# A change to a kernel

A Trainium2 kernel in raw Bass. Each change is traced through the code before it is run; then its result is given, and at the end why.

## The inputs

From the reference program:

~~~python
D_MODEL = 1024
BATCH = 1
SEQ = 1024
DEPTH = 1
DEC_BATCH = 1
DEC_SEQ = 32
PAST_LEN = 512
CHUNK = 64
NORM_EPS = 1e-6
ML_HEADS = 4
ML_HEAD_DIM = 128
ML_WIDTH = ML_HEADS * ML_HEAD_DIM
SWA_HEADS = 8
SWA_KV_HEADS = 2
SWA_GROUP = SWA_HEADS // SWA_KV_HEADS
SWA_HEAD_DIM = 64
SWA_WIDTH = SWA_HEADS * SWA_HEAD_DIM
SWA_KV_WIDTH = SWA_KV_HEADS * SWA_HEAD_DIM
WINDOW = 128
WINDOW_CHUNKS = WINDOW // CHUNK
ROPE_THETA = 500000.0
ROPE_DIM = SWA_HEAD_DIM // 4
MIX_WIDTH = ML_WIDTH + SWA_WIDTH
IN_SPLITS = (ML_WIDTH, 2 * ML_WIDTH, 3 * ML_WIDTH, 4 * ML_WIDTH, 4 * ML_WIDTH + ML_HEADS, 4 * ML_WIDTH + 2 * ML_HEADS, 4 * ML_WIDTH + 2 * ML_HEADS + SWA_WIDTH, 4 * ML_WIDTH + 2 * ML_HEADS + SWA_WIDTH + SWA_KV_WIDTH)
IN_COLS = 4 * ML_WIDTH + 2 * ML_HEADS + SWA_WIDTH + 2 * SWA_KV_WIDTH
PEER_HEADS = 8
N_KEYS = 128
N_EXPERTS = N_KEYS * N_KEYS
PEER_TOPK = 16
PEER_KEY_DIM = 256
PEER_HALF = PEER_KEY_DIM // 2
PEER_BLOCK = 128
~~~

The reference program's inputs, by name, type and shape:

~~~text
x_prompt: float32 [1, 1024, 1024]
x_sample: float32 [1, 32, 1024]
cache_swa_k: float32 [1, 1, 128, 2, 64]
cache_swa_v: float32 [1, 1, 128, 2, 64]
state_mlstm_c: float32 [1, 1, 4, 128, 128]
state_mlstm_n: float32 [1, 1, 4, 128]
state_mlstm_m: float32 [1, 1, 4]
norm_mix_w: float32 [1, 1024]
w_in: float32 [1, 1024, 2824]
mlstm_if_bias: float32 [1, 8]
mlstm_norm_w: float32 [1, 512]
swa_sinks: float32 [1, 8]
w_out: float32 [1, 1024, 1024]
norm_ffn_w: float32 [1, 1024]
peer_w_q: float32 [1, 1024, 2048]
peer_sub_keys_1: float32 [1, 128, 128]
peer_sub_keys_2: float32 [1, 128, 128]
peer_u: float32 [1, 16384, 1024]
peer_v: float32 [1, 16384, 1024]
norm_final_w: float32 [1024]
~~~

## The kernel

This version passes the check below. Parts that the changes do not touch are left out, as marked.

~~~python
from contextlib import ExitStack
import concourse.bass as bass
import numpy as np
from concourse import mybir
F32 = mybir.dt.float32
U32 = mybir.dt.uint32
I32 = mybir.dt.int32
ALU = mybir.AluOpType
ACT = mybir.ActivationFunctionType
AX = mybir.AxisListType
P = 128
D = 1024
DC = D // P
# ... lines 14 to 25 left out
PH, NK, TOPK = 8, 128, 16
QC = 2 * PH
EPS = 1e-6
BIG = 1e30
LOW = -3.0e38
TILES = 1 + SEQ // P
SAMPLE = TILES - 1
OFF_Q, OFF_K, OFF_O = 0, MW, 2 * MW
OFF_G = 3 * MW
OFF_SQ = OFF_G + 2 * MH
OFF_SK = OFF_SQ + QH * HD
OFF_SV = OFF_SK + KVH * HD
PJ = OFF_SV + KVH * HD
# ... lines 39 to 46 stand in the diff
ORDER = [0, 1, 2, 3, 5, 6, 7, SAMPLE, FIRST]
AT_S, AT_LAST = TILES - 2, TILES - 1
CHUNKS_AGAIN = [2, 5, 0, 1, 3, 4]
JOB_AT = [0, 4, 8, 12, 14]
PERIOD = 18
JOBS = len(JOB_AT)
TRANSPOSE_AT = {AGAIN - 1: FIRST, AGAIN + 2: FIRST + 1, AGAIN + 6: FIRST + 2, AGAIN + 10: FIRST + 3, AGAIN + 12: FIRST + 4}
RMS_AT = {AGAIN - 1: FIRST, AGAIN + 1: FIRST + 1, AGAIN + 5: FIRST + 2, AGAIN + 9: FIRST + 3, AGAIN + 11: FIRST + 4}
HT_AT = {AGAIN - 1: FIRST, AGAIN + 2: FIRST + 1, AGAIN + 6: FIRST + 2, AGAIN + 10: FIRST + 3, AGAIN + 12: FIRST + 4}
JOB_ACT = {0: 3, 1: 7, 2: 11, 3: 13, 4: 17}
SUM_PE, SUM_ACT = 14, 15
NORM_AT = {t + 2: m for t, m in RMS_AT.items()}
PE_AT = [("qk_transpose", 0, 5), ("gate_sums", 0, 11), ("spread_max", 0, 15), ("products", 0, 21), ("outer", 0, 25),
# ... lines 60 to 102 left out
def job_copied(q):
    p, i = divmod(q, JOBS)
# ... lines 105 to 123 left out
def program(nc, x_prompt, x_sample, cache_k, cache_v, st_c, st_n, st_m, norm_mix_w, w_in, if_bias, mnorm_w, sinks,
            w_out, norm_ffn_w, w_q, keys_1, keys_2, peer_u, peer_v, norm_final_w, rot_tab,
            y, kp, vp, cp, np_, mp, ks, vs, cs, ns, ms):
    xp_d = x_prompt.rearrange("a s d -> (a s) d")
    xs_d = x_sample.rearrange("a s d -> (a s) d")
    u_d = peer_u.rearrange("a e d -> (a e) d")
    v_d = peer_v.rearrange("a e d -> (a e) d")
    proj_d = nc.dram_tensor("proj_scratch", (TILES * P, COLS), F32, kind="Internal").ap()
    def x_rows(m):
        return xs_d if m == SAMPLE else xp_d[m * P:(m + 1) * P, :]
    def row0(m):
        return 0 if m == SAMPLE else (m + 1) * P
    with ExitStack() as ctx:
        def sb(name, shape, dt=F32):
            return ctx.enter_context(nc.sbuf_tensor(name, shape, dt))
        def sem(name):
# ... lines 140 to 148 stand in the diff
        reg = sb("reg", [P, 2052])
        qkT = reg[:, 0:1024].rearrange("p (h t) -> p h t", h=8)
        junk = reg[:, 512:1024].rearrange("p (h e) -> p h e", h=MH)
        dT = reg[:, 1024:1536].rearrange("p (h t) -> p h t", h=MH)
        num = reg[:, 1536:2052].rearrange("p (h e) -> p h e", h=MH)
        rows = reg[0:MH, 1536:1920].rearrange("p (a t) -> p a t", a=3)
        rt = reg[:, 1024:1024 + 4 * (QH + KVH) * ROT].rearrange("p (i h r) -> p i h r", i=4, r=ROT)
        qr = reg[:, 0:512].rearrange("p (j g d) -> p j g d", j=GRP, g=KVH)
        qTs = reg[:, 512:1024].rearrange("p (j t) -> p j t", j=GRP)
# ... lines 158 to 163 stand in the diff
        ct = sb("ct", [P, MH, 129])
        mb = sb("mb", [P, MH])
        mrow = sb("mrow", [MH, 1])
        ktw = sb("ktw", [P, 2 * P])
        vprev = sb("vprev", [P, P])
        sc = sb("sc", [P, QC, NK])
        rot = sb("rot", [P, 2 * ROT])
        g8 = sb("g8", [P, 8])
        gab = sb("gab", [P, 3, MH])
        lf = sb("lf", [P, 2, MH])
        acol = sb("acol", [P, MH])
        bsum = sb("bsum", [P, 8])
        ea = sb("ea", [P, 12])
# ... lines 177 to 181 left out
        nmw = sb("nmw", [P, DC])
# ... lines 183 to 197 left out
        wk = sb("wk", [P, 2, TOPK, SUB])
        part = sb("part", [P, 512])
# ... lines 200 to 202 left out
        rept = sb("rept", [P, SUB])
# ... lines 204 to 211 left out
        ffw = sb("ffw", [SUB + DC, P])
        kT = sb("kT", [P, 2, NK])
        epsc = sb("epsc", [P, 1])
        x1 = [ring[:, b, :] for b in range(2)]
        tail = DC * COLS
        hT1 = [a.rearrange("p (k t) -> p k t", k=DC) for a in (ring[:, 2, :], weights[:, tail:tail + D], ch[1][:, :], xt[1][:, :])]
        wout_first = [ring[:, 4 + 4 * b:8 + 4 * b, :].rearrange("p a d -> p (a d)").rearrange("p (k c) -> p k c", k=DC) for b in range(2)]
        wq_first = [ring[:, 4 + 2 * b:6 + 2 * b, :].rearrange("p a d -> p (a d)").rearrange("p (k c) -> p k c", k=DC) for b in range(4)]
        room = weights[:, DC * D + 2 * PH * 2 * NK:]
        wpiece = [room[:, 2048 * b:2048 * (b + 1)].rearrange("p (k c) -> p k c", k=4) for b in range(3)]
        hT1_again = [a.rearrange("p (k t) -> p k t", k=DC) for a in
                     (reg[:, 0:1024], room[:, 6144:7168], room[:, 7168:8192], room[:, 9216:9472], room[:, 8192:9216])]
        po_again = [room[:, 9472:9984], room[:, 9984:10496]]
        x1_again = [reg[:, 1024:2048], room[:, 10496:11520]]
# ... lines 226 to 232 stand in the diff
        nm8 = ch[1][0:DC, 3 * P:4 * P]
        mx = ctx.enter_context(nc.psum_tensor("mx", [P, 4, 512], F32))
        h2p = ctx.enter_context(nc.psum_tensor("h2p", [P, D], F32))
        acc = ctx.enter_context(nc.psum_tensor("acc", [P, D], F32))
        pbank = [acc[:, c % 2 * 512:c % 2 * 512 + PC[c][1]] for c in range(NC_)]
        unit_bank = [acc[:, 0:512], acc[:, 512:1024]]
        bcol, blast = mx[:, 0, 0:4], mx[:, 0, 4:8]
        gcol, glast = mx[:, 0, 8:12], mx[:, 0, 12:16]
        brow, arow = mx[0:MH, 0, 16:144], mx[0:MH, 0, 144:272]
        const_in, pool_const, const_ready = sem("const_in"), sem("pool_const"), sem("const_ready")
        nmw_in, keys_landed, nmw_transposed, nmw_ready = sem("nmw_in"), sem("keys_landed"), sem("nmw_transposed"), sem("nmw_ready")
        win_in, x1_in, x1_again_in = [sem(f"win_in{c}") for c in range(NC_)], [sem("x1_in0"), sem("x1_in1")], [sem("x1_again_in0"), sem("x1_again_in1")]
        rms1_ready, rinv1_ready, h1_transposed = sem("rms1_ready"), sem("rinv1_ready"), sem("h1_transposed")
        hT1_act, hT1_dve, chunk_ready = sem("hT1_act"), sem("hT1_dve"), sem("chunk_ready")
# ... lines 247 to 252 stand in the diff
        gates_ready, softplus_ready, lf_ready = sem("gates_ready"), sem("softplus_ready"), sem("lf_ready")
        qk_transposed, mqT_ready, mkT_ready = sem("qk_transposed"), sem("mqT_ready"), sem("mkT_ready")
        sums_ready, qk_ready, grow_ready = sem("sums_ready"), sem("qk_ready"), sem("grow_ready")
        gb_ready, dT_ready, exparg_ready, ex_ready = sem("gb_ready"), sem("dT_ready"), sem("exparg_ready"), sem("ex_ready")
        wT_ready, num_ready, inter_ready = sem("wT_ready"), sem("num_ready"), sem("inter_ready")
        den_ready, dc_ready, state_ready, mrms_ready = sem("den_ready"), sem("dc_ready"), sem("state_ready"), sem("mrms_ready")
        rope_ready, qr_ready, swa_transposed = sem("rope_ready"), sem("qr_ready"), sem("swa_transposed")
        sqT_ready, skT_ready, swa_scored = sem("sqT_ready"), sem("skT_ready"), sem("swa_scored")
        smarg_ready, probs_ready, probs_transposed = sem("smarg_ready"), sem("probs_ready"), sem("probs_transposed")
        pT_act, pT_dve, attn_ready, cat_ready = sem("pT_act"), sem("pT_dve"), sem("attn_ready"), sem("cat_ready")
        rows_transposed, t8_act, t8_dve = sem("rows_transposed"), sem("t8_act"), sem("t8_dve")
        mixed_ready, x2_ready, rms2_ready, h2_ready = sem("mixed_ready"), sem("x2_ready"), sem("rms2_ready"), sem("h2_ready")
        query_ready, qT_ready, keys_scored, sc_ready = sem("query_ready"), sem("qT_ready"), sem("keys_scored"), sem("sc_ready")
        stashed, summed, half_used = sem("stashed"), sem("summed"), sem("half_used")
        wpiece_in, po_again_out = [sem(f"wpiece_in{i}") for i in range(3)], [sem("po_again_out0"), sem("po_again_out1")]
        topk_done, h2p_set = sem("topk_done"), sem("h2p_set")
        u_in = [sem(f"u_in{i}") for i in range(NU)]
        v_in = [sem(f"v_in{i}") for i in range(NV)]
        u_free, v_free = sem("u_free"), sem("v_free")
        exp_ready, dots_done, gelu_ready, wk_ready = sem("exp_ready"), sem("dots_done"), sem("gelu_ready"), sem("wk_ready")
        part_ready, sub_ready, sub_out = sem("part_ready"), sem("sub_ready"), sem("sub_out")
        yrms_ready, y_ready, y_out = sem("yrms_ready"), sem("y_ready"), sem("y_out")
        fiw_set = sem("fiw_set")
        wout_first_in, wq_first_in = [sem(f"wout_first_in{i}") for i in range(2)], [sem(f"wq_first_in{i}") for i in range(4)]
        first_used, first_scored, first_kept = sem("first_used"), sem("first_scored"), sem("first_kept")
        outs_done, st_ready, st_copied, st_out = sem("outs_done"), sem("st_ready"), sem("st_copied"), sem("st_out")
        def copy_probs(eng, half, n):
            copy = eng.copy if half == 0 else eng.tensor_copy
            src = mx[:, 2 * half:2 * half + 2, :].rearrange("p b (h w t) -> p (b h) w t", h=2, w=2)
            dst = pT[:, 4 * half:4 * half + 4, :, :]
# ... lines 283 to 286 left out
        def _(sp):
# ... lines 288 to 299 left out
            def load_piece(i):
                c0, w = PC[CHUNKS_AGAIN[i // 2]]
                k0 = i % 2 * 4 * P
                sp.dma_start(wpiece[i % 3][:, :, 0:w], w_in[0, k0:k0 + 4 * P, c0:c0 + w].rearrange("(k p) c -> p k c", p=P)).then_inc(wpiece_in[i % 3], 16)
# ... lines 304 to 308 left out
            def load_p(m):
# ... lines 310 to 316 left out
                sp.dma_start(pj[0:n, 0:OFF_O], proj_d[r:r + n, 0:2 * MW]).then_inc(p_in, 16)
                sp.dma_start(vx[0:n, :, 0:MD], proj_d[r:r + n, 2 * MW:3 * MW].rearrange("t (h e) -> t h e", h=MH)).then_inc(p_in, 16)
                sp.dma_start(pj[0:n, OFF_O:PJ], proj_d[r:r + n, 3 * MW:COLS]).then_inc(p_in, 16)
# ... lines 320 to 328 left out
            def store_state(c, n_, m_, count):
                sp.wait_ge(st_copied, count)
                sp.dma_start(c[0, 0].rearrange("h e d -> e h d"), ch[count - 1][:, 0:MW].rearrange("e (h d) -> e h d", h=MH)).then_inc(st_out, 16)
                sp.dma_start(n_[0, 0], ch[count - 1][0:MH, 512:640]).then_inc(st_out, 16)
                sp.dma_start(m_[0, 0].rearrange("(h a) -> h a", a=1), mrow[:, :]).then_inc(st_out, 16)
            def store_unit(n):
                c, m = UNITS[n]
                sp.wait_ge(chunk_dve if n % 2 else chunk_act, 3 + n // 2 + 1)
                (c0, w), b = PC[c], UNIT_PO[n]
                sp.dma_start(proj_d[row0(m):row0(m) + P, c0:c0 + w], po[b][:, 0:w]).then_inc(proj_out[b], 16)
            def load_win(c):
                c0, w = PC[c]
                sp.dma_start(win_s[c], w_in[0, :, c0:c0 + w].rearrange("(k p) c -> p k c", p=P)).then_inc(win_in[c], 16)
            def load_wq(k):
                sp.dma_start(wq_s[:, k:k + 2, :], w_q[0, k * P:(k + 2) * P, :].rearrange("(k p) c -> p k c", p=P)).then_inc(wq_in, 16)
            def load_wout_first(b):
                sp.dma_start(wout_first[b], w_out[0, :, b * 512:b * 512 + 512].rearrange("(k p) c -> p k c", p=P)).then_inc(wout_first_in[b], 16)
# ... lines 346 to 352 stand in the diff
                for i in range(2):
                    load_piece(i)
                load_x1_again(FIRST + 1)
                load_p(FIRST)
                load_piece(2)
                for p in range(NC_):
                    for i in range(JOBS - 1):
                        if p == 0 and i < 3:
                            load_x1_again(FIRST + 2 + i)
                        store_again(p, i)
                    if p + 1 < NC_:
                        sp.wait_ge(half_used, p + 1)
                        load_piece(2 * p + 3)
                    sp.wait_ge(chunk_ready, NC_ * FIRST + JOBS * (p + 1))
# ... lines 367 to 383 left out
            sp.dma_start(ffw[0:DC, :], norm_ffn_w[0].rearrange("(k c) -> k c", c=P)).then_inc(const_in, 16)
            sp.dma_start(ffw[SUB:SUB + DC, :], norm_final_w.rearrange("(k c) -> k c", c=P)).then_inc(const_in, 16)
# ... lines 386 to 404 left out
            sp.wait_ge(mixed_ready, 1)
# ... lines 406 to 414 left out
            sp.wait_ge(query_ready, 2)
            load_wq_first(7)
            for n in range(BEHIND + 1, BEHIND + 3):
                store_unit(n)
            for b in range(10):
                sp.wait_ge(proj_out[b], stored(b, BEHIND + 3))
            load_p(1)
            for n in range(BEHIND + 3, len(UNITS)):
                store_unit(n)
                if UNITS[n][1] == FIRST - 1:
                    sp.wait_ge(chunk_ready, NC_ + n + 1)
                    load_wq(2 * (UNITS[n][0] - 2))
# ... lines 427 to 432 stand in the diff
                if m == SAMPLE:
                    sp.wait_ge(rope_ready, SAMPLE)
                    sp.dma_start(kp[0, 0].rearrange("s g d -> s (g d)"), pj[:, OFF_SK:OFF_SV]).then_inc(outs_done, 16)
                    sp.dma_start(vp[0, 0].rearrange("s g d -> s (g d)"), pj[:, OFF_SV:PJ]).then_inc(outs_done, 16)
                    store_state(cp, np_, mp, 1)
                    sp.wait_ge(st_out, 16 * 3)
                    sp.dma_start(ch[0][:, 0:MW].rearrange("e (h d) -> e h d", h=MH), st_c[0, 0].rearrange("h e d -> e h d")).then_inc(state_in, 16)
                    sp.dma_start(ch[0][0:MH, 512:640], st_n[0, 0]).then_inc(state_in, 16)
                    sp.dma_start(ch[0][:, 640:768], cache_k[0, 0].rearrange("s g d -> s (g d)")).then_inc(state_in, 16)
                    sp.dma_start(vprev[:, :], cache_v[0, 0].rearrange("s g d -> s (g d)")).then_inc(state_in, 16)
                    sp.dma_start(mb[:, :], st_m[0, 0].partition_broadcast(P)).then_inc(state_in, 16)
# ... lines 444 to 449 stand in the diff
            sp.dma_start(ks[0, 0, WIN - DEC:WIN].rearrange("s g d -> s (g d)"), pj[0:DEC, OFF_SK:OFF_SV]).then_inc(outs_done, 16)
            sp.dma_start(vs[0, 0, WIN - DEC:WIN].rearrange("s g d -> s (g d)"), pj[0:DEC, OFF_SV:PJ]).then_inc(outs_done, 16)
            store_state(cs, ns, ms, 2)
            store_y(TILES - 2)
            store_y(TILES - 1)
            sp.wait_ge(st_out, 16 * 6)
            sp.wait_ge(outs_done, 16 * 6)
            sp.wait_ge(y_out, 16 * TILES)
        @block.gpsimd
        def _(pool):
            for t, v in ((ident, 0.0), (triu, 1.0), (dmask, 0.0), (ones, 1.0), (wmask, 0.0), (ea, 0.0)):
                pool.memset(t[:], v)
            pool.iota(iota_i[:, :], [[1, TOPK]], base=0, channel_multiplier=0)
            pool.drain()
            pool.affine_select(out=ident[:, :], in_=ident[:, :], compare_op=ALU.not_equal, fill=1.0, base=0,
                               pattern=[[-1, P]], channel_multiplier=1)
            for t, fill in ((triu, 0.0), (dmask, BIG)):
                pool.affine_select(out=t[:, :], in_=t[:, :], compare_op=ALU.is_ge, fill=fill, base=0,
                                   pattern=[[1, P]], channel_multiplier=-1)
            pool.memset(wmask[:, 0:2], -BIG)
            pool.memset(wmask[0:CHUNK, 3:4], -BIG)
            pool.drain().then_inc(pool_const, 1)
            def gather_u(g, k):
                n = TOPK * g + k
                if k == 0:
# ... lines 475 to 492 stand in the diff
            for g in range(GROUPS):
                for k in range(TOPK):
                    if g + 1 < GROUPS:
                        gather_u(g + 1, k)
                    gather_v(g, k)
        @block.scalar
        def _(act):
            S = nc.scalar
            def rms1(m):
                a, b = m if m < FIRST else m - FIRST, m % 2
                if m < FIRST:
                    act.wait_ge(x1_in[b], 16 * (m // 2 + 1))
# ... lines 505 to 514 left out
                S.activation(nr1[:, a, 1:2], nr1[:, a, 0:1], ACT.Sqrt, scale=1.0 / D, bias=epsc[:, 0:1])
                act.drain().then_inc(rms1_ready, 1)
            def hT1_copy(m):
# ... lines 518 to 520 left out
                to, src = (hT1[m], h2p[:, 0:512]) if m < FIRST else (hT1_again[m - FIRST], mx[:, 0, :])
# ... lines 522 to 547 left out
            def sum_copy(p):
# ... lines 549 to 551 left out
                S.copy(po_again[1][0:SUB, 0:w], mx[0:SUB, 1, 0:w])
                act.drain().then_inc(chunk_act, 1)
            def unit_copy(n):
# ... lines 555 to 559 left out
                S.activation(po[b][:, 0:PC[c][1]], unit_bank[n % 2][:, 0:PC[c][1]], ACT.Copy, scale=nr1[:, m, 2:3])
# ... lines 561 to 578 left out
            def copy_state_out(count):
                act.wait_ge(st_ready, count)
                S.copy(ch[count - 1][:, 0:MW], mx[:, 0, :])
                S.copy(ch[count - 1][0:MH, 512:640], mx[0:MH, 1, 0:P])
                act.drain().then_inc(st_copied, 1)
            def mix(s, i, m):
# ... lines 585 to 609 left out
                elif s == "squares":
# ... lines 611 to 615 left out
                    S.activation(pj[0:n, OFF_O:OFF_G], pj[0:n, OFF_O:OFF_G], ACT.Sigmoid)
                    act.drain().then_inc(mrms_ready, 1)
                elif s == "order_heads":
                    act.wait_ge(rope_ready, m + 1)
                    S.activation(qr[0:n], pj[0:n, OFF_SQ:OFF_SK].rearrange("p (g j d) -> p j g d", g=KVH, j=GRP), ACT.Copy, scale=HD ** -0.5)
# ... lines 621 to 637 left out
                elif s in ("cat_copy", "h2_copy"):
                    second = int(s == "h2_copy")
                    act.wait_ge(rows_transposed, 2 * m + 1 + second)
                    S.copy(t8[:, 4:8, 0:n], mx[:, 1, :].rearrange("p (k t) -> p k t", k=4)[:, :, 0:n])
                    act.drain().then_inc(t8_act, 1)
                elif s == "norm_root":
                    act.wait_ge(x2_ready, m + 1)
                    S.activation(ch[m % 2][0:n, :], xt[m % 2][0:n, :], ACT.Square, accum_out=nr[0:n, 0:1])
                    act.drain()
                    S.activation(nr[0:n, 1:2], nr[0:n, 0:1], ACT.Sqrt, scale=1.0 / D, bias=epsc[0:n, 0:1])
                    act.drain().then_inc(rms2_ready, 1)
                elif s == "query_copy" and m == SAMPLE:
# ... lines 650 to 653 left out
                    elif i == 2:
                        act.wait_ge(query_ready, 4 * m + 2)
                        S.copy(qT[:, :, 0:n].rearrange("p (b c) t -> p b c t", b=4), mx[:, :, 0:4 * SUB].rearrange("p b (c t) -> p b c t", c=4))
# ... lines 657 to 691 left out
            def gather_parts(q):
                s = q % 4
                other = slice((s + 2) % 4 * SUB, (s + 2) % 4 * SUB + SUB)
# ... lines 695 to 698 left out
                S.copy(part[other, :], acc[other, 512:])
                act.drain().then_inc(part_ready, 1)
            def square_rows(q):
                m, s = q // 4, q % 4
                act.wait_ge(sub_out, q + 1)
                if s == 3 or m == SAMPLE:
# ... lines 705 to 707 left out
                    S.activation(part[0:n, :], xt[m % 2][0:n, 0:512], ACT.Square, scale=D ** -0.5, accum_out=yr[0:n, 0:1])
                    act.drain()
                    S.activation(yr[0:n, 3:4], yr[0:n, 0:1], ACT.Identity, bias=epsc[0:n, 0:1])
                    S.activation(part[0:n, :], xt[m % 2][0:n, 512:], ACT.Square, scale=D ** -0.5, accum_out=yr[0:n, 4:5])
# ... lines 712 to 763 left out
        def _(dve):
# ... lines 765 to 770 left out
            for q in range(P // SUB):
                r = slice(q * SUB, (q + 1) * SUB)
# ... lines 773 to 781 left out
            def hT1_copy(m):
                n = rows_of(ORDER[m])
                dve.wait_ge(h1_transposed, m + 1)
                V.tensor_tensor(hT1[m][:, 4:8, 0:n], h2p[:, 512:].rearrange("p (k t) -> p k t", k=4)[:, :, 0:n], bc(nmw[:, 4:8].unsqueeze(2), P, 4, n), ALU.mult)
                dve.drain().then_inc(hT1_dve, 1)
            def chunk_copy(c):
                dve.wait_ge(chunk_ready, c + 1)
                V.tensor_scalar(first[c], pbank[c], nr1[:, 0, 2:3], None, ALU.mult)
                dve.drain().then_inc(chunk_dve, 1)
            def unit_copy(n):
# ... lines 792 to 795 left out
                V.tensor_scalar(po[b][:, 0:PC[c][1]], unit_bank[n % 2][:, 0:PC[c][1]], nr1[:, m, 2:3], None, ALU.mult)
                dve.drain().then_inc(chunk_dve, 1)
            def set_nmw():
                dve.wait_ge(nmw_transposed, 1)
                V.tensor_copy(nmw[:, :], mx[:, 2, 0:DC])
# ... lines 801 to 828 left out
            def mix(s, i, m):
                n = rows_of(m)
                if s == "gates":
# ... lines 832 to 838 left out
                    V.tensor_tensor(g8[0:n, :], pj[0:n, OFF_G:OFF_SQ], bias8[0:n, :], ALU.add)
                    dve.drain()
                    V.scalar_tensor_tensor(gab[0:n, 0, :], g8[0:n, 4:8], -1.0, g8[0:n, 4:8], ALU.mult, ALU.max)
                    dve.drain().then_inc(gates_ready, 1)
                elif s == "qk_copy":
# ... lines 844 to 846 left out
                    V.tensor_scalar(lf[0:n, 1, :], lf[0:n, 0, :], -1.0, None, ALU.mult)
                    dve.drain().then_inc(lf_ready, 1)
                    dve.wait_ge(qk_transposed, m + 1)
                    V.tensor_scalar(qkT[:, 4:8, 0:n], mx[:, 3, :].rearrange("p (h t) -> p h t", h=4)[:, :, 0:n], MD ** -0.5, None, ALU.mult)
# ... lines 851 to 863 left out
                elif s == "decay_args":
                    dve.wait_ge(gb_ready, m + 1)
                    V.tensor_tensor(ea[0:n, 0:4], mb[0:n, :], gcol[0:n, :], ALU.subtract)
                    V.scalar_tensor_tensor(ea[0:n, 4:8], gcol[0:n, :], -1.0, bsum[0:n, 0:4], ALU.mult, ALU.subtract)
# ... lines 868 to 871 left out
                elif s == "decay_weights":
                    dve.wait_ge(dT_ready, m + 1)
                    dve.wait_ge(qk_ready, m + 1)
                    pk = pj[0:n, OFF_K:OFF_O].rearrange("p (h d) -> p h d", h=MH)
                    V.scalar_tensor_tensor(pk, pk, MD ** -0.5, bc(dT[0:n, :, n - 1:n], n, MH, MD), ALU.mult, ALU.mult)
                    dve.drain()
                    V.tensor_tensor(dT[0:n, :, 0:n], mx[0:n, 2, :].rearrange("p (h t) -> p h t", h=MH)[:, :, 0:n], dT[0:n, :, 0:n], ALU.mult)
                    dve.drain().then_inc(wT_ready, 1)
                elif s == "mlstm_out":
# ... lines 881 to 886 left out
                    V.scalar_tensor_tensor(d4[0:n, 0, :], den, -1.0, den, ALU.mult, ALU.max)
# ... lines 888 to 892 left out
                elif s == "new_state":
                    dve.wait_ge(dc_ready, m + 1)
                    for h in range(MH):
                        V.scalar_tensor_tensor(ct[:, h, :], ct[:, h, :], ex[:, 8 + h:9 + h], mx[:, 2 + h // 2, h % 2 * 129:h % 2 * 129 + 129], ALU.mult, ALU.add)
                    dve.drain().then_inc(state_ready, 1)
                elif s == "rotate":
                    qk = pj[0:n, OFF_SQ:OFF_SV].rearrange("p (h d) -> p h d", d=HD)
# ... lines 900 to 902 left out
                    for j, (a, b) in enumerate(((xa, cos), (xb, sin), (xb, cos), (xa, sin))):
                        V.tensor_tensor(rt[0:n, j], a, b, ALU.mult)
# ... lines 905 to 908 left out
                elif s == "mlstm_cat":
# ... lines 910 to 912 left out
                    V.tensor_tensor(d4[0:n, 5, :], d4[0:n, 0, :], d4[0:n, 2, :], ALU.mult)
# ... lines 914 to 916 left out
                    for h in range(MH):
                        V.scalar_tensor_tensor(ch[m % 2][0:n, h * MD:(h + 1) * MD], num[0:n, h, 0:MD], d4[0:n, 5, h:h + 1],
                                               pj[0:n, OFF_O + h * MD:OFF_O + (h + 1) * MD], ALU.mult, ALU.mult)
# ... lines 920 to 927 left out
                elif s == "softmax_args":
# ... lines 929 to 931 left out
                    V.tensor_scalar(s8[0:n, 1, :], s8[0:n, 5, :], -1.0, None, ALU.mult)
# ... lines 933 to 943 left out
                elif s == "concat":
                    dve.wait_ge(attn_ready, m + 1)
                    V.tensor_tensor(ch[m % 2][0:n, MW:D].rearrange("p (h d) -> p h d", h=QH), mx[0:n, 0, :].rearrange("p (h d) -> p h d", h=QH),
                                    bc(s8[0:n, 5, :].unsqueeze(2), n, QH, HD), ALU.mult)
                    if m < SAMPLE - 1:
                        V.tensor_copy(ktw[:, 0:WIN], ktw[:, WIN:2 * WIN])
                        V.tensor_copy(vprev[:, :], pj[:, OFF_SV:PJ])
# ... lines 951 to 958 left out
                elif s == "cat_copy":
                    dve.wait_ge(rows_transposed, 2 * m + 1)
                    V.tensor_tensor(t8[:, 0:4, 0:n], mx[:, 0, :].rearrange("p (k t) -> p k t", k=4)[:, :, 0:n],
                                    bc(mnw[:, :].unsqueeze(2), P, MH, n), ALU.mult)
                    dve.drain().then_inc(t8_dve, 1)
                elif s == "h2_copy":
                    dve.wait_ge(rows_transposed, 2 * m + 2)
                    V.tensor_copy(t8[:, 0:4, 0:n], mx[:, 0, :].rearrange("p (k t) -> p k t", k=4)[:, :, 0:n])
                    dve.drain().then_inc(t8_dve, 1)
                elif s == "residual":
                    dve.wait_ge(mixed_ready, m + 1)
# ... lines 970 to 972 left out
                elif s == "normalise":
# ... lines 974 to 976 left out
                    V.scalar_tensor_tensor(ch[m % 2][0:n, :], xt[m % 2][0:n, :], nr[0:n, 2:3],
                                           mx[0:n, 0:2, :].rearrange("p b c -> p (b c)"), ALU.mult, ALU.mult)
                    dve.drain().then_inc(h2_ready, 1)
            def topk(g, stage):
# ... lines 981 to 1013 left out
                elif stage == 4:
                    V.max_index(sel[:, 0:8], tp[:, 0:8], cd)
                    V.tensor_scalar(ntop[:, g % 3:g % 3 + 1], tp[:, 0:1], -1.0, None, ALU.mult)
# ... lines 1017 to 1022 left out
                elif stage == 8:
# ... lines 1024 to 1028 left out
                    V.tensor_tensor(cand, cand, bc(i2f[:, 0, :].unsqueeze(1), P, TOPK, TOPK), ALU.mult)
                elif stage == 9:
# ... lines 1031 to 1034 left out
                    V.tensor_tensor(cand, cand, bc(i2f[:, 1, :].unsqueeze(1), P, TOPK, TOPK), ALU.mult)
                    dve.drain()
                    V.tensor_reduce(r2[:, 1, :], cand, AX.X, ALU.add)
                elif stage == 10:
                    V.scalar_tensor_tensor(idx[:, g % 4, :], r2[:, 0, :], float(NK), r2[:, 1, :], ALU.mult, ALU.add)
                    dve.drain().then_inc(topk_done, 1)
            def weigh(g):
# ... lines 1042 to 1045 left out
                V.scalar_tensor_tensor(coef[:, g % 2, :], gl[:, :], ez[:, 1:2], ew[:, :], ALU.mult, ALU.mult)
# ... lines 1047 to 1049 left out
                V.tensor_tensor(wk[:, g % 2, :, :], bc(rept[:, :].unsqueeze(1), P, TOPK, SUB), bc(coef[:, g % 2, :].unsqueeze(2), P, TOPK, SUB), ALU.mult)
                dve.drain().then_inc(wk_ready, 1)
            def add_rows(q):
                m, s = q // 4, q % 4
                r = slice(s * SUB, (s + 1) * SUB)
                dve.wait_ge(sub_ready, q + 1)
                V.tensor_tensor(xt[m % 2][r, :], xt[m % 2][r, :], acc[r, :], ALU.add)
                dve.drain().then_inc(sub_out, 1)
            def finish(m):
# ... lines 1059 to 1063 left out
                V.scalar_tensor_tensor(xt[m % 2][0:n, :], xt[m % 2][0:n, :], yr[0:n, 2:3], mx[0:n, 2:4, :].rearrange("p b c -> p (b c)"), ALU.mult, ALU.mult)
# ... lines 1065 to 1072 left out
                    mix(s, i, 0)
                    if s == "normalise":
                        unit_copy(BEHIND)
            for stage in range(11):
                topk(0, stage)
            steps = by_slot(DVE_AT)
            for g in range(-1, GROUPS - 1):
                for k in range(TOPK):
                    t, n = TOPK * g + k, TOPK * (g + 1) + k
                    ahead = k == 0 and g % 2 and 0 < g < GROUPS - 3 and g != 8 * FIRST - 3
                    if ahead:
                        weigh(g)
                        topk(g + 3, 0)
# ... lines 1086 to 1092 stand in the diff
                    if k == (1 if AGAIN <= t < slot_of(FIRST, 0) and g % 2 == 0 else 0) and g >= 0 and not ahead:
                        weigh(g)
                    if t in UNIT_DVE:
                        unit_copy(UNIT_DVE[t])
                    if k == 6 and g > 0 and g % 2 == 0:
                        add_rows(g // 2 - 1)
                    if k == 14 and g == 8 * SAMPLE:
                        finish(SAMPLE - 1)
                    if g < 0:
                        if k <= 10:
                            topk(1, k)
                    elif g == 0:
                        for stage in (2 * k, 2 * k + 1):
# ... lines 1106 to 1123 left out
        def _(pe):
            T = nc.tensor
            def transpose1(m):
                n, b = rows_of(ORDER[m]), m % 2
                if m < FIRST:
                    pe.wait_ge(x1_in[b], 16 * (m // 2 + 1))
                    x, to = x1[b], [h2p[:, 0:512], h2p[:, 512:]]
# ... lines 1131 to 1138 left out
                for k in range(DC):
                    last = T.transpose(to[k // 4][:, k % 4 * P:k % 4 * P + n], x[0:n, k * P:(k + 1) * P], ident[0:n, 0:n])
                last.then_inc(h1_transposed, 1)
            def project(c):
# ... lines 1143 to 1148 left out
                for k in range(DC):
                    last = T.matmul(pbank[c], hT1[0][:, k, :], win_s[c][:, k, :], start=k == 0, stop=k == DC - 1)
                last.then_inc(chunk_ready, 1)
            def project_unit(n, halves=(0, 1)):
                c, m = UNITS[n]
                for half in halves:
                    if half == 0:
# ... lines 1156 to 1159 left out
                    for k in range(4 * half, 4 * half + 4):
                        last = T.matmul(unit_bank[n % 2][:, 0:PC[c][1]], hT1[m][:, k, :], win_s[c][:, k, :], start=k == 0, stop=k == DC - 1)
                    if half == 1:
                        last.then_inc(chunk_ready, 1)
            def job(p, i, half):
                c, q = CHUNKS_AGAIN[p], JOBS * p + i
                w, bank = PC[c][1], mx[:, 2 + q % 2, 0:PC[c][1]]
                if half == 0:
# ... lines 1168 to 1171 left out
                if i == 0:
                    n = 2 * p + half
                    pe.wait_ge(wpiece_in[n % 3], 16 * (n // 3 + 1))
                if i == AT_S - FIRST:
                    for a in range(2):
                        for j in range(4):
                            k = 2 * j + a
                            last = T.matmul(mx[j * SUB:(j + 1) * SUB, 2 + q % 2, 0:w], hT1_again[i][:, k, 0:SUB], wpiece[(2 * p + k // 4) % 3][:, k % 4, 0:w],
                                            start=a == 0, stop=a == 1)
                else:
                    for k in range(4):
                        last = T.matmul(bank, hT1_again[i][:, 4 * half + k, :], wpiece[(2 * p + half) % 3][:, k, 0:w], start=half + k == 0, stop=half == 1 and k == 3)
                if half == 1 or i == AT_S - FIRST:
# ... lines 1185 to 1187 left out
            def sum_parts(p):
                w = PC[CHUNKS_AGAIN[p]][1]
                pe.wait_ge(chunk_act, 3 * FIRST + 6 * p + 4)
                T.matmul(mx[0:SUB, 1, 0:w], rept[:, :], parts_s[:, 0:w], start=True, stop=True).then_inc(summed, 1)
# ... lines 1192 to 1203 left out
            def transpose_nmw():
                pe.wait_ge(nmw_in, 16)
                T.transpose(mx[:, 2, 0:DC], nm8, ident[0:DC, 0:DC]).then_inc(nmw_transposed, 1)
# ... lines 1207 to 1212 left out
            def transpose_state():
                pe.wait_ge(state_in, 16 * 6)
                for h in range(MH):
                    T.transpose(mx[:, 0, h * P:(h + 1) * P], ch[0][:, h * P:(h + 1) * P], ident[:, :])
                T.transpose(mx[:, 1, 0:MH], ch[0][0:MH, 512:640], ident[0:MH, 0:MH])
                T.transpose(mx[:, 2, 0:P], ch[0][:, 640:768], ident[:, :]).then_inc(stateT_ready, 1)
# ... lines 1219 to 1224 left out
            def mix(s, i, m):
                n = rows_of(m)
                if s == "qk_transpose":
# ... lines 1228 to 1239 left out
                    for a, off in ((0, OFF_Q), (1, OFF_K)):
                        for h in range(MH):
                            last = T.transpose(mx[:, 2 + a, h * P:h * P + n], pj[0:n, off + h * MD:off + (h + 1) * MD], ident[0:n, 0:n])
# ... lines 1243 to 1273 left out
                elif s == "outer":
                    pe.wait_ge(inter_ready, m + 1)
                    for h in range(MH):
                        last = T.matmul(mx[:, 2 + h // 2, h % 2 * 129:h % 2 * 129 + 129], pj[0:n, OFF_K + h * MD:OFF_K + (h + 1) * MD], vx[0:n, h, :], start=True, stop=True)
                    last.then_inc(dc_ready, 1)
                elif s == "attn_transpose":
# ... lines 1280 to 1283 left out
                    T.transpose(mx[:, 1, 0:n], pj[0:n, OFF_SK:OFF_SV], ident[0:n, 0:n]).then_inc(swa_transposed, 1)
                elif s == "attn_scores":
# ... lines 1286 to 1291 left out
                    for h in range(QH):
                        r = slice(h // GRP * HD, h // GRP * HD + HD)
# ... lines 1294 to 1302 left out
                elif s == "attn_out":
                    pe.wait_ge(pT_act, m + 1)
                    pe.wait_ge(pT_dve, m + 1)
                    for h in range(QH):
                        g = h // GRP * HD
                        T.matmul(mx[0:n, 0, h * HD:(h + 1) * HD], pT[:, h, 0, 0:n], vprev[:, g:g + HD], start=True, stop=False)
                        last = T.matmul(mx[0:n, 0, h * HD:(h + 1) * HD], pT[0:n, h, 1, 0:n], pj[0:n, OFF_SV + g:OFF_SV + g + HD], start=False, stop=True)
                    last.then_inc(attn_ready, 1)
                elif s == "final_weights":
                    if m >= 2:
                        final_weights()
                elif s in ("cat_transpose", "h2_transpose"):
                    pe.wait_ge(cat_ready if s == "cat_transpose" else h2_ready, m + 1)
                    for k in range(DC):
                        last = T.transpose(mx[:, k // 4, k % 4 * P:k % 4 * P + n], ch[m % 2][0:n, k * P:(k + 1) * P], ident[0:n, 0:n])
                    last.then_inc(rows_transposed, 1)
                elif s == "ffn_weights":
                    pe.wait_ge(t8_act, 2 * m + 1)
                    pe.wait_ge(t8_dve, 2 * m + 1)
# ... lines 1322 to 1337 stand in the diff
                    elif m == 0 and i == 3:
                        last.then_inc(first_used, 1)
                elif s == "query":
                    if i == 0:
                        pe.wait_ge(t8_act, 2 * m + 2)
                        pe.wait_ge(t8_dve, 2 * m + 2)
                        if m in (1, FIRST):
                            pe.wait_ge(wq_in, 16 * (4 if m == 1 else 7))
                    if m == SAMPLE:
                        query_sample(i)
                        return
                    if m == 0 and i % 2 == 0:
                        pe.wait_ge(wq_first_in[i // 2 % 4], 16 * (i // 8 + 1))
                    for k in range(DC):
                        w = wq_first[i // 2 % 4][:, k, i % 2 * NK:(i % 2 + 1) * NK] if m == 0 else wq_s[:, k, i * NK:(i + 1) * NK]
                        last = T.matmul(mx[:, i // 4, i % 4 * P:i % 4 * P + n], w, t8[:, k, 0:n], start=k == 0, stop=k == DC - 1)
# ... lines 1354 to 1357 left out
                elif s == "score_keys":
                    if i == 0:
                        pe.wait_ge(qT_ready, 4 * (m + 1) if m < SAMPLE else 4 * SAMPLE + 2)
                    if i * SUB < n:
                        for c in range(8 if m == 0 and i == 0 else 0, QC):
                            q, col = c // 2 % 4 * SUB, (c // 8 * 2 + c % 2) * NK
                            last = T.matmul(mx[q:q + SUB, i, col:col + NK], qT[:, c, i * SUB:(i + 1) * SUB], kT[:, c % 2, :], start=True, stop=True)
                        if (i + 1) * SUB == n:
                            last.then_inc(keys_scored, 1)
            def query_sample(i):
                if i < DC:
                    for j in range(4):
                        last = T.matmul(mx[j * SUB:(j + 1) * SUB, 0, :], t8[:, i, 0:SUB], wq_s[:, i, j * 512:(j + 1) * 512], start=i == 0, stop=i == DC - 1)
                    if i == DC - 1:
                        last.then_inc(query_ready, 1)
                elif i == 10:
                    pe.wait_ge(qT_ready, 4 * SAMPLE + 1)
                    for c in range(QC):
                        j = slice(c // 4 * SUB, (c // 4 + 1) * SUB)
                        last = T.transpose(mx[:, c // 4, c % 4 * SUB:(c % 4 + 1) * SUB], qrow[j, c % 4 * NK:(c % 4 + 1) * NK], ident[j, j])
                    last.then_inc(query_ready, 1)
            def score_first():
                pe.wait_ge(qT_ready, 2)
                for c in range(8):
                    q = c // 2 * SUB
                    last = T.matmul(mx[q:q + SUB, 0, c % 2 * NK:(c % 2 + 1) * NK], qT[:, c, 0:SUB], kT[:, c % 2, :], start=True, stop=True)
                last.then_inc(first_scored, 1)
            def final_weights():
                for k in range(DC):
                    last = T.matmul(mx[:, 2 + k // 4, k % 4 * P:(k % 4 + 1) * P], ident[SUB:SUB + DC, SUB + k:SUB + k + 1].broadcast_to([DC, P]),
                                    ffw[SUB:SUB + DC, :], start=True, stop=True)
                last.then_inc(fiw_set, 1)
            def spread_rows(q):
                m, s = q // 4, q % 4
                r = slice(s * SUB, (s + 1) * SUB)
# ... lines 1393 to 1395 left out
                for half in range(2):
                    cols = slice(half * 512, half * 512 + 512)
                    for j in range(4):
                        last = T.matmul(h2p[j * SUB:(j + 1) * SUB, cols], ident[r, r], ch[m % 2][r, cols], start=True, stop=True)
                last.then_inc(h2p_set, 1)
            def gather_parts(q):
                m, s = q // 4, q % 4
                r = slice(s * SUB, (s + 1) * SUB)
                other = slice((s + 2) % 4 * SUB, (s + 2) % 4 * SUB + SUB)
                pe.wait_ge(part_ready, q + 1)
                T.matmul(acc[r, 512:], ident[other, other], part[other, :], start=True, stop=True).then_inc(sub_ready, 1)
# ... lines 1407 to 1427 left out
            for g in range(-1, GROUPS):
                for k in range(TOPK):
                    t = TOPK * g + k
                    if t in UNIT_PE:
                        project_unit(UNIT_PE[t])
                    if k == 2 and g > 0 and g % 2 == 0:
                        gather_parts(g // 2 - 1)
                    if k == TOPK - 1 and g % 2 == 0 and g + 2 < GROUPS:
                        spread_rows(g // 2 + 1)
                    if g >= 0 and t > 0:
                        if k == 0 or t == 1:
                            pe.wait_ge(wk_ready, g + 1)
                            if g % 2 == 0:
                                begin_parts(g // 2)
                        for n in (0, 1) if t == 1 else (t,):
# ... lines 1443 to 1449 stand in the diff
                        mix(s, i, m)
                    if t in TRANSPOSE_AT:
                        transpose1(TRANSPOSE_AT[t])
                    for p in range(NC_):
                        for i, at in enumerate(JOB_AT):
                            for half in range(2):
                                if t == AGAIN + PERIOD * p + at + 2 * half and (half == 0 or i != AT_S - FIRST):
                                    job(p, i, half)
                        if t == AGAIN + PERIOD * p + SUM_PE:
                            sum_parts(p)
                    if t == window(SAMPLE) + 1:
                        store_state(1)
                    if t == window(SAMPLE) + 13:
# ... lines 1463 to 1469 left out
_INS = ["x_prompt", "x_sample", "cache_swa_k", "cache_swa_v", "state_mlstm_c", "state_mlstm_n", "state_mlstm_m",
        "norm_mix_w", "w_in", "mlstm_if_bias", "mlstm_norm_w", "swa_sinks", "w_out", "norm_ffn_w", "peer_w_q",
        "peer_sub_keys_1", "peer_sub_keys_2", "peer_u", "peer_v", "norm_final_w"]
_OUTS = [(TILES * P, D), (1, 1, WIN, KVH, HD), (1, 1, WIN, KVH, HD), (1, 1, MH, MD, MD), (1, 1, MH, MD), (1, 1, MH),
# ... lines 1474 to 1481 left out
def kernel(**inputs):
# ... lines 1483 to 1496 left out
    return (y[P:].reshape(1, SEQ, D), y[:DEC].reshape(1, DEC, D), *got[1:])
~~~

## The check

Each version is built for the chip and then run in the instruction-level simulator with its race detector on. The run must end, and the outputs must be finite and agree with the reference within bounds. A version can fail by a data race, a semaphore race, a deadlock, NaN or inf, wrong values, a read of memory that it has not written, or a refusal by the build. The simulator fills memory that was never written with NaN and refuses most reads of bytes that still belong to an earlier tile.

## Change 1, to the kernel above

~~~diff
--- before.py
+++ after.py
@@ -39,8 +39,10 @@
 PC = [(c, min(512, COLS - c)) for c in range(0, COLS, 512)]
 NC_ = len(PC)
 SUB = 32
-NU = 6
-NV = 7
+RU, RV = 6, 7
+NU = 7
+NV = 10
+WK = 4
 GROUPS = 2 * (SEQ // SUB + 1)
 FIRST = 4
 AGAIN = 304
@@ -140,9 +142,12 @@
             return ctx.enter_context(nc.semaphore(name))
         weights = sb("weights", [P, DC * 2 * PH * NK + DC * D])
         win_s = [weights[:, DC * c0:DC * (c0 + w)].rearrange("p (k c) -> p k c", k=DC) for c0, w in PC]
-        wout_s = weights[:, 0:DC * D].rearrange("p (k c) -> p k c", k=DC)
+        wout_s = weights[:, 0:WK * D].rearrange("p (k c) -> p k c", k=WK)
         wq_s = weights[:, DC * D:].rearrange("p (k c) -> p k c", k=DC)
-        ring = sb("ring", [P, NU + NV, D])
+        ring = sb("ring", [P, RU + RV, D])
+        spare = [weights[:, (WK + i) * D:(WK + i + 1) * D] for i in range(NU - RU + NV - RV)]
+        u_slot = [ring[:, b, :] for b in range(RU)] + spare[:NU - RU]
+        v_slot = [ring[:, RU + b, :] for b in range(RV)] + spare[NU - RU:]
         pj = sb("pj", [P, PJ])
         xt = [sb(f"xt{i}", [P, D]) for i in range(2)]
         ch = [sb(f"ch{i}", [P, D]) for i in range(2)]
@@ -158,6 +163,7 @@
         sm = reg[:, 0:2048].rearrange("p (h s) -> p h s", h=QH)
         t8 = reg[:, 0:1024].rearrange("p (k t) -> p k t", k=DC)
         qrow = reg[:, 1024:1536]
+        wout_pass = [pj[:, 0:D], pj[:, D:2 * D], reg[:, D:2 * D]]
         pT = pj[:, 0:2048].rearrange("p (h b t) -> p h b t", h=QH, b=2)
         qT = pj[:, 0:2048].rearrange("p (c t) -> p c t", c=QC)
         vx = sb("vx", [P, MH, 129])
@@ -226,7 +232,7 @@
         parts_s = room[:, 11520:12032]
         stash = pj[:, 0:QC * NK]
         po = [sc[:, 4 * b:4 * b + 4, :].rearrange("p c k -> p (c k)") for b in range(4)]
-        po += [part[:, :]] + [ring[:, NU + 4, 0:512]] + [a[:, h * 512:h * 512 + 512] for a in (ring[:, NU + 5, :], ring[:, NU + 6, :]) for h in range(2)]
+        po += [part[:, :]] + [ring[:, RU + 4, 0:512]] + [a[:, h * 512:h * 512 + 512] for a in (ring[:, RU + 5, :], ring[:, RU + 6, :]) for h in range(2)]
         first = [pj[:, 0:512], pj[:, 512:1024], vx[:, :, 0:MD], pj[:, 1024:1536], pj[:, 1536:2048], pj[:, 2048:PJ]]
         keys_in = ch[1][:, 0:2 * P]
         mn4 = ch[1][0:MH, 2 * P:3 * P]
@@ -247,6 +253,7 @@
         chunk_act, chunk_dve = sem("chunk_act"), sem("chunk_dve")
         proj_out = [sem(f"proj_out{b}") for b in range(10)]
         wout_in, wq_in = sem("wout_in"), sem("wq_in")
+        wout_pass_in, wout_last_in = sem("wout_pass_in"), sem("wout_last_in")
         keysT_ready, keysT_copied = sem("keysT_ready"), sem("keysT_copied")
         state_in, stateT_ready, state_set = sem("state_in"), sem("stateT_ready"), sem("state_set")
         p_in, x_in = sem("p_in"), sem("x_in")
@@ -346,7 +353,14 @@
             def load_wq_first(j):
                 sp.dma_start(wq_first[j % 4], w_q[0, :, j * 256:j * 256 + 256].rearrange("(k p) c -> p k c", p=P)).then_inc(wq_first_in[j % 4], 16)
             def load_wout():
-                sp.dma_start(wout_s, w_out[0].rearrange("(k p) c -> p k c", p=P)).then_inc(wout_in, 16)
+                sp.dma_start(wout_s, w_out[0, 0:WK * P].rearrange("(k p) c -> p k c", p=P)).then_inc(wout_in, 16)
+            def pass_wout(m):
+                sp.wait_ge(attn_ready, m + 1)
+                for j in range(3):
+                    k = WK + j
+                    sp.dma_start(wout_pass[j], w_out[0, k * P:(k + 1) * P, :]).then_inc(wout_pass_in, 16)
+                sp.wait_ge(rows_transposed, 2 * m + 1)
+                sp.dma_start(ch[m % 2][:, :], w_out[0, (DC - 1) * P:DC * P, :]).then_inc(wout_last_in, 16)
             def project_again():
                 load_x1_again(FIRST)
                 sp.wait_ge(query_ready, 4 * FIRST)
@@ -427,6 +441,7 @@
             load_x(1)
             for b in range(10):
                 sp.wait_ge(proj_out[b], stored(b, len(UNITS)))
+            pass_wout(1)
             for m in range(2, TILES):
                 if m == FIRST:
                     project_again()
@@ -444,6 +459,7 @@
                     sp.dma_start(mrow[:, :], st_m[0, 0].rearrange("(h a) -> h a", a=1)).then_inc(state_in, 16)
                 if m != FIRST:
                     load_p(m)
+                pass_wout(m)
                 store_y(m - 2)
                 load_x(m)
             sp.wait_ge(rope_ready, TILES)
@@ -475,18 +491,18 @@
                     pool.wait_ge(topk_done, g + 1)
                 if n >= NU:
                     pool.wait_ge(u_free, n - NU + 1)
-                elif n >= NU - 2:
+                elif RU - 2 <= n < RU:
                     pool.wait_ge(query_ready, 3)
-                pool.indirect_dma_start(ring[:, n % NU, :], None, u_d,
+                pool.indirect_dma_start(u_slot[n % NU], None, u_d,
                                         bass.IndirectOffsetOnAxis(ap=idx[:, g % 4, k:k + 1], axis=0)).then_inc(u_in[n % NU], 16)
             def gather_v(g, k):
                 n = TOPK * g + k
                 if n >= NV:
                     pool.wait_ge(v_free, n - NV + 1)
-                elif n >= NV - 3:
-                    for b in {NV - 3: (5,), NV - 2: (6, 7), NV - 1: (8, 9)}[n]:
+                elif RV - 3 <= n < RV:
+                    for b in {RV - 3: (5,), RV - 2: (6, 7), RV - 1: (8, 9)}[n]:
                         pool.wait_ge(proj_out[b], stored(b, len(UNITS)))
-                pool.indirect_dma_start(ring[:, NU + n % NV, :], None, v_d,
+                pool.indirect_dma_start(v_slot[n % NV], None, v_d,
                                         bass.IndirectOffsetOnAxis(ap=idx[:, g % 4, k:k + 1], axis=0)).then_inc(v_in[n % NV], 16)
             for k in range(TOPK):
                 gather_u(0, k)
@@ -1086,7 +1102,7 @@
                     if k == 0 and g % 2:
                         dve.wait_ge(h2p_set, (g + 1) // 2 + 1)
                     dve.wait_ge(u_in[n % NU], 16 * (n // NU + 1))
-                    V.scalar_tensor_tensor(ring[:, n % NU, :], ring[:, n % NU, :], 1.0, h2p[:, :], ALU.mult, ALU.mult,
+                    V.scalar_tensor_tensor(u_slot[n % NU], u_slot[n % NU], 1.0, h2p[:, :], ALU.mult, ALU.mult,
                                            accum_out=dots[:, (g + 1) % 2, k:k + 1]).then_inc(u_free, 1)
                     if k == TOPK - 1:
                         dve.drain().then_inc(dots_done, 1)
@@ -1322,16 +1338,28 @@
                     for k in range(DC):
                         T.matmul(mx[0:n, k // 4, k % 4 * P:(k % 4 + 1) * P], ident[0:DC, k:k + 1].broadcast_to([DC, n]), ffw[0:DC, :], start=True, stop=True)
                 elif s == "out_proj":
-                    half, k0 = i // 4, i % 4 * 2
+                    pairs = [(i // 4, i % 4 * 2 + a) for a in range(2)]
+                    if m > 0:
+                        pairs = [divmod(2 * i + a, DC - 1) for a in range(2)] if i < DC - 1 else [(0, DC - 1), (1, DC - 1)]
                     if i == 0:
                         if m >= 2:
                             pe.wait_ge(y_ready, m - 1)
                         if m == 1:
                             pe.wait_ge(wout_in, 16)
                     if m == 0 and i % 4 == 0:
-                        pe.wait_ge(wout_first_in[half], 16)
-                    for k in (k0, k0 + 1):
-                        w = wout_first[half][:, k, :] if m == 0 else wout_s[:, k, half * 512:half * 512 + 512]
+                        pe.wait_ge(wout_first_in[i // 4], 16)
+                    if m > 0 and i == WK // 2:
+                        pe.wait_ge(wout_pass_in, 16 * 3 * m)
+                    if m > 0 and i == DC - 1:
+                        pe.wait_ge(wout_last_in, 16 * m)
+                    for half, k in pairs:
+                        cols = slice(half * 512, half * 512 + 512)
+                        if m == 0:
+                            w = wout_first[half][:, k, :]
+                        elif k < WK:
+                            w = wout_s[:, k, cols]
+                        else:
+                            w = (wout_pass + [ch[m % 2][:, :]])[k - WK][:, cols]
                         last = T.matmul(mx[0:n, 2 + half, :], t8[:, k, 0:n], w, start=k == 0, stop=k == DC - 1)
                     if i == 7:
                         last.then_inc(mixed_ready, 1)
@@ -1443,7 +1471,7 @@
                             pe.wait_ge(v_in[n % NV], 16 * (n // NV + 1))
                             for half in range(2):
                                 cols, j = slice(half * 512, half * 512 + 512), (g // 2 + 2 * half) % 4 * SUB
-                                last = T.matmul(acc[j:j + SUB, cols], wk[:, g % 2, n % TOPK, :], ring[:, NU + n % NV, cols],
+                                last = T.matmul(acc[j:j + SUB, cols], wk[:, g % 2, n % TOPK, :], v_slot[n % NV][:, cols],
                                                 start=g % 2 == 0 and n % TOPK == 0, stop=g % 2 == 1 and k == TOPK - 1)
                             last.then_inc(v_free, 1)
                     for s, i, m in steps.get(t, ()):
~~~

### Trace

1. Hunks in order.
 - Constants: `RU, RV = 6, 7`, `NU = 7`, `NV = 10`, `WK = 4`.
 - Buffers: `wout_s` shrinks to weights[0:4096]. `spare` is four 1024-column slots at weights[4096:8192]. `u_slot` and `v_slot` lists appear.
 - `wout_pass` aliases pj[0:1024], pj[1024:2048] and reg[1024:2048].
 - `po` is rewritten with `RU`, same addresses.
 - Semaphores `wout_pass_in` and `wout_last_in`.
 - SP: `load_wout` loads four row blocks. `pass_wout(m)` streams blocks 4..6, then block 7 into ch[m%2]. It is called for m=1 and then in the loop between `load_p(m)` and `store_y(m - 2)`.
 - Pool: ring guards keyed to RU, RV.
 - DVE and PE: slot lists; `out_proj` gets a new order of pairs and two waits.

2. Do the slots cover distinct bytes? `spare` has 7-6+10-7 = 4 entries: columns 4096, 5120, 6144 and 7168. `u_slot` takes the first, `v_slot` the other three. `wq_s` starts at 8192 and `room` at 8192+4096 = 12288. The ring still has 13 slots. No overlap, and SBUF growth is nil apart from names.

3. Ring counts. gather_u n=7 waits u_free 1 and writes slot 0; n=16 waits u_free 10 and writes slot 2, whose last user was n=9, the tenth op. gather_v n=10 waits v_free 1; n=25 waits 16, slot 5, last user n=15. PE waits `16 * (n // NV + 1)` on v_in[n % NV]. DVE does the same with NU. The counts agree.

4. Does the first use of a spare slot overwrite live data? weights[4096:8192] was win_s chunk 1. gather_u(0,6) has no wait of its own, but n=4 and 5 on the same queue waited query_ready 3, and k=0 waited topk_done 1. SP treats chunks from index BEHIND+3 on as c>=2 (`load_wq(2 * (c - 2))` would be negative otherwise), and units up to BEHIND+2 belong to tile 0's phase. gather_v n=7..9 follow n=4..6, which wait for all stores in banks 5..9. The slot placement of the units is left out; nothing printed contradicts safety.

5. Do deeper rings let idx be rewritten under a gather? At DVE iteration G, slot 10, u_in for gather_u(G+1,10) implies gather_v(G,9) was issued, which waited v_free 16G, so the gathers of group G-1 have landed. Stage 10 cannot come before slot 10 at one stage a slot from slot 0. The deciding lines are partly left out; the printed ones hold.

6. `out_proj` pairs for m>0: i=0 gives (0,0),(0,1); i=2 gives (0,4),(0,5); i=3 gives (0,6),(1,0); i=6 gives (1,5),(1,6); i=7 gives (0,7),(1,7). Each half starts at k=0 and stops at k=7. The halves lie in banks 2 and 3, so the two open groups do not share a zero region (the Trainium skill's PSUM page clears one bank per `first_mm`). The wait at i=2 precedes the first k=4, the wait at i=7 precedes k=7. `last` at i=7 is the final matmul, so `mixed_ready` is right.

7. Semaphores: `wout_pass_in` takes 48 per tile and PE waits 48m. The next three DMAs are issued only after attn_ready m+2, which PE gives after its wait for tile m. So no increment of a later tile can fill an earlier count; `wout_last_in` likewise.

8. Are pj[0:2048] and reg[1024:2048] dead when attn_ready reaches m+1? `attn_out` is the reader of pT. Its waits pT_act and pT_dve put the earlier readers on ACT and DVE (sigmoid, `mlstm_cat`, qr) behind it. The concat copy reads pj from OFF_SV = 2184. `sm` in reg was transposed before. ch[m%2] is written after rows_transposed 2m+1, so cat_transpose has read it, and `norm_root` writes it only after x2_ready, hence after `mixed_ready`. The writes in are ordered.

9. Does SP block itself? pass_wout(m) needs attn_ready and rows_transposed, neither of which needs store_y(m-2) or load_x(m). Residual needs x_in after that. No cycle shows.

10. Who overwrites the new buffers afterwards? qT into pj follows query_ready, which PE gives after `out_proj`; the same holds for qrow in the sample tile. load_p(m+1) must already follow the qT reads. The remaining writer is `x1_again = [reg[:, 1024:2048], room[...]]`: its element 0 is exactly wout_pass[2].

11. Who writes x1_again[0] first? `project_again()` begins with `load_x1_again(FIRST)`, and only then `sp.wait_ge(query_ready, 4 * FIRST)`. It runs at m == 4, straight after the SP work of m=3: pass_wout(3), store_y(1), load_x(3). pass_wout(3) ends once rows_transposed is 7, which is cat_transpose of tile 3, before tile 3's `out_proj`.

12. Does something between order it after `out_proj` of tile 3? store_y(1) needs y_ready 2, but `out_proj` of tile 3 itself waits `pe.wait_ge(y_ready, m - 1)` = 2 at i=0, so y_ready 2 comes before that projection, not after it. load_x(3) needs xt[1], which tile 1's output store frees. Neither printed need implies mixed_ready 4.

13. Why was this sound earlier? y_ready 2 comes from finish(1), which multiplies by mx banks 2 and 3, filled by `final_weights` in tile 3's steps, whose branch stands after `attn_out`. So the earlier order left reg[1024:2048] dead: `sm` was consumed, and t8 is only reg[0:1024]. The new version makes reg[1024:2048] live until the (1,6) matmul at i=6.

14. The body of load_x1_again is left out. A wait on mixed_ready or later there would close this. The placement before the query_ready wait suggests an early load, and the old code needed nothing later than attention. On the printed lines, the x1 DMA into reg[1024:2048] is unordered with PE reads of block 6 at i=3 and i=6.

15. Ranking: slots, counts, pair order and the first writes close. The open place is the load for FIRST into reg[1024:2048] against tile 3's out_proj reads: a race by missing order, which a detector would report before any wrong value. The unseen body leaves some chance of a pass. The forecast is a data race.

Verdict before the run: it fails with a data race (chance of passing: 37 in 100).

### Result

The version failed with a data race.

~~~text
RaceCondition: Single-core race (core 0)
WRITE(reg) without proper synchronization with prior op READ(reg) which is PE instruction #1949, but this WRITE is only synchronized with PE instructions through #1914. The current op is SDMA packets on HWDGE queue of SP (qSPDynamicHW) engines 0,1,2,3,4,5,6,7,8,9,10,11,12,13,14,15 (#84 on engine 0).
Prior Instruction I-20320 :  PE Matmult out=[dt.float32@mx_set+1024:[[2048, 128], [1, 512]]] in=[dt.float32@reg_set+1024:[[2052, 128], [1, 512]], dt.float32@reg_set+768:[[2052, 128], [1, 128]]] start_tensor_calc=False stop_tensor_calc=False tile_size=(128, 128) tile_position=(0, 0) 
Current Instruction I-202 :  SP DMACopy out=[dt.float32@reg_set+1024:[[2052, 128], [1, 1024]]] in=[dt.float32@in_x_prompt_dram_set+655360:[[1024, 128], [1, 1024]]] queue=qSPDynamicHW mode=Copy oob_is_err=True cce_op=AluOpType.bypass single_packet=False ant_dge_precooked=True  update:S[x1_again_in0]+=16
~~~

## Trying a fix

Step 14 found it. I-202 is `load_x1_again(FIRST)`, reading row 640, tile 5. It overwrites `wout_pass[2]`, which PE #1949 reads as block 6 (stationary reg+768). SP is ordered only through PE #1914. The load needs tile 3's `mixed_ready`, count `FIRST`.

~~~diff
--- before.py
+++ after.py
@@ -363,4 +363,5 @@
                 sp.dma_start(ch[m % 2][:, :], w_out[0, (DC - 1) * P:DC * P, :]).then_inc(wout_last_in, 16)
             def project_again():
+                sp.wait_ge(mixed_ready, FIRST)
                 load_x1_again(FIRST)
                 sp.wait_ge(query_ready, 4 * FIRST)
~~~

Tiles 0 to 3 each raise `mixed_ready` once, so count 4 follows tile 3's last `out_proj` matmul and both block 6 reads. The new risk is a deadlock, if a consumer of the load stood ahead of that projection. It likely does not: `hT1_again[0]` shares reg[0:1024] with `t8`, so its copy must already follow tile 3's queries. A fault in tiles 4 to 8 could still be hidden. Chance of passing: 85 in 100.

The patched version passed the check.

The run confirms that the wait closes the race and causes no deadlock, with tiles 4 to 8 now run; the patched version was not run on a chip. The patch cures the fault: count 4 comes after both block 6 reads. It gives up the early load beside tile 3's `out_proj`. Moving the load below `sp.wait_ge(query_ready, 4 * FIRST)` should also order it, since PE runs tile 3's queries after its `out_proj`; that was not run, and the increments of `query_ready` for these tiles are left out. The placing of the load's consumers was rightly marked "likely", since it rests on left-out lines.

## Why change 1 failed

A write must be ordered after every earlier read of its bytes; here the reader is on PE and the writer is a DMA issued from SP, so only a wait can give that order, and the race message reports that it is missing. A chip could be harmed too: the Trainium skill's architecture overview calls unsynchronised access to the same memory a real hazard, and here activations could replace weights in mid-projection (not run). Before the change, `out_proj` read weights, `t8` and, for tile 0, the ring, so it read nothing in reg[1024:2048].

The trace in hindsight. The forecast was right. Step 11, with the alias at the end of step 10 and the `y_ready` order in step 12, decided it, and step 13's last reader, the (1,6) matmul at i=6, recounts correctly.

Step 10 is false in "The remaining writer is `x1_again`": `dT` (reg[1024:1536]), `rt`, `num` (reg[1536:2052]) and `sm` (reg[0:2048]) also alias those bytes and are used in the next tile; `decay_weights` visibly writes `dT`.

Step 5's "one stage a slot" is false for `g == 0`, where the printed `for stage in (2 * k, 2 * k + 1)` takes two stages a slot. Step 12 is false in "printed need": the bodies of `store_y` and `load_x` are left out.

Step 4's argument about units (its `load_wq` line runs only for units of tile `FIRST - 1`), step 5's placing of the stages in later groups, step 8's order of the earlier readers, step 9's needs of `attn_ready` and `rows_transposed`, step 13's order read from branch position, and step 14's unseen body of `load_x1_again` rest on left-out lines. The failing run settles steps 12 and 14: no sufficient wait stood in those bodies. The pass of the patched version settles the conclusions of steps 4, 5, 8 and 9 for the simulator.

To carry over. When a change streams new data into an aliased scratch region, list every other name over those bytes and check that each later writer, prefetch DMAs on the issuing queue included, is ordered after the new readers too, by a wait or otherwise, and not only after the old ones.
